# A change to a kernel

A Trainium2 kernel in raw Bass for eight cores. Each change is traced through the code before it is run; then its result is given, and at the end why.

## The inputs

From the reference program:

~~~python
D_MODEL = 1024
BATCH = 1
SEQ = 512
DEPTH = 1
CTX_LEN = 256
GRID_W = 64
A_HEADS = 8
A_DH = 64
A_DV = 2 * A_DH
A_WIDTH = A_HEADS * A_DV
H_HEADS = 8
H_DK = 128
H_DV = 128
H_WIDTH = H_HEADS * H_DV
CHUNK = 64
Q_BLOCK = 128
ROPE_BASE = 10000.0
EPS = 1e-6
IN_COLS = (
    ("attn_k", A_HEADS * 2 * A_DH),
    ("attn_v", A_WIDTH),
    ("hgrn_i", H_WIDTH),
    ("hgrn_f_fwd", H_HEADS * H_DK),
    ("hgrn_f_bwd", H_HEADS * H_DK),
    ("attn_q", A_HEADS * 2 * A_DH),
    ("hgrn_q", H_HEADS * H_DK),
    ("attn_z", A_WIDTH),
    ("hgrn_z", H_WIDTH),
    ("merge_gate", 2 * D_MODEL),
)
IN_WIDTH = (4 * A_HEADS * A_DH + A_WIDTH + H_WIDTH + 3 * H_HEADS * H_DK
            + A_WIDTH + H_WIDTH + 2 * D_MODEL)
kernel_name = "hybrid_diffattn_hgrn2_dit_layer"
_drawn_inputs = setup_inputs
def setup_inputs(seed: int = 0) -> dict:
    key = jax.random.key(seed)
    ks = jax.random.split(key, 24)
    D = D_MODEL
    def nrm(k, shape, s):
        return jax.random.normal(k, shape, jnp.float32) * s
    return {
        "x": nrm(ks[0], (BATCH, SEQ, D), 1.0),
        "c": nrm(ks[1], (BATCH, D), 1.0),
        "ctx": nrm(ks[2], (BATCH, CTX_LEN, D), 1.0),
        "c_ctx": nrm(ks[3], (D,), 1.0),
        "w_mod": nrm(ks[4], (DEPTH, D, 3 * D), D ** -0.5),
        "b_mod": nrm(ks[5], (DEPTH, 3 * D), 0.02),
        "norm_gain": 1.0 + nrm(ks[6], (DEPTH, D), 0.02),
        "w_in": nrm(ks[7], (DEPTH, D, IN_WIDTH), D ** -0.5),
        "q_norm_gain": 1.0 + nrm(ks[8], (DEPTH, A_DH), 0.02),
        "k_norm_gain": 1.0 + nrm(ks[9], (DEPTH, A_DH), 0.02),
        "lambda_q1": nrm(ks[10], (DEPTH, A_DH), 0.1),
        "lambda_k1": nrm(ks[11], (DEPTH, A_DH), 0.1),
        "lambda_q2": nrm(ks[12], (DEPTH, A_DH), 0.1),
        "lambda_k2": nrm(ks[13], (DEPTH, A_DH), 0.1),
        "subln_gain": 1.0 + nrm(ks[14], (DEPTH, A_DV), 0.02),
        "hgrn_lb_fwd": nrm(ks[15], (DEPTH + 1, H_HEADS * H_DK), 0.5),
        "hgrn_lb_bwd": nrm(ks[16], (DEPTH + 1, H_HEADS * H_DK), 0.5),
        "hgrn_norm_gain": 1.0 + nrm(ks[17], (DEPTH, H_DV), 0.02),
        "w_br_attn": nrm(ks[18], (DEPTH, A_WIDTH, D), A_WIDTH ** -0.5),
        "w_br_hgrn": nrm(ks[19], (DEPTH, H_WIDTH, D), H_WIDTH ** -0.5),
        "w_out": nrm(ks[20], (DEPTH, D, D), D ** -0.5),
    }
def setup_inputs(seed=0):
    import zlib
    import numpy as np
    out = dict(_drawn_inputs(seed))
    spreads = {}
    factors = {'b_mod': 3.099,
     'norm_gain': 7.153,
     'q_norm_gain': 8.0,
     'k_norm_gain': 8.0,
     'lambda_q1': 8.0,
     'lambda_q2': 4.428,
     'subln_gain': 8.0,
     'hgrn_lb_fwd': 8.0,
     'hgrn_lb_bwd': 8.0,
     'hgrn_norm_gain': 8.0}
    for name, (base, spread) in spreads.items():
        noise = np.random.default_rng([zlib.crc32(name.encode()), seed]).standard_normal(out[name].shape)
        drawn = base * np.exp(spread * noise) if base else spread * noise
        out[name] = jnp.asarray(drawn.astype(out[name].dtype))
    for name, factor in factors.items():
        out[name] = (out[name] * factor).astype(out[name].dtype)
    return out
~~~

## The kernel

This version passes the check below. Parts that the changes do not touch are left out, as marked.

~~~python
from contextlib import ExitStack
import concourse.bass as bass
from concourse import mybir
F32 = mybir.dt.float32
F32R = mybir.dt.float32r
I32 = mybir.dt.int32
ALU = mybir.AluOpType
ACT = mybir.ActivationFunctionType
AX = mybir.AxisListType
CORES = 8
P = 128
D = 1024
KB = D // P
# ... lines 14 to 16 left out
TOK = TL // CORES
# ... lines 18 to 20 left out
HEADS = 8
DH = 64
HO = HEADS * TOK
LEVELS = 6
UC = 256
RING = 3
SLOTS = 3
# ... lines 28 to 35 left out
for _n, _w in (("cc", 2 * KB), ("bm", 3 * KB), ("ng", KB), ("lb", 4 * HEADS), ("parts", 2), ("ident", P),
               ("gH", 1), ("gA", 1), ("gq", 1), ("gk", DH), ("sel", TOK), ("cosl", 4 * DH), ("sinl", 4 * DH),
               ("coso", TOK), ("sino", TOK), ("pairs", P), ("rot", P), ("mf", NEAR), ("mb", NEAR)):
    SMALL[_n] = slice(_at, _at + _w)
    _at += _w
SMALL_COLS = _at
SMALL_FIRST = SMALL["gH"].start
# ... lines 43 to 51 stand in the diff
        steps.append(what)
        while waiting:
            steps.append(("join",) + waiting.pop())
    def product():
        what = next(own)
        step("own", *what)
        waiting.append(what)
# ... lines 59 to 84 left out
    steps.append(("join",) + waiting.pop())
    return steps
STEPS = first_steps()
UNITS = list(MOD)
for _s in STEPS:
    if _s[0] in ("f", "b"):
        UNITS.append(_s)
    elif _s[0] == "own":
        UNITS.append(_s[1:])
# ... lines 94 to 122 stand in the diff
    def __call__(self, ins):
        self.n += 1
        ins.then_inc(self.sem, 1)
        self.eng.wait_ge(self.sem, self.n)
def hybrid_layer(nc, a, out):
    with ExitStack() as ctx:
        def sem(name):
            return ctx.enter_context(nc.semaphore(name))
        top = [(nc.sbuf_base + 63) // 64 * 64]
        def place(name, shape, dt=F32, offset=None):
            size = 4
            for d in shape[1:]:
                size *= d
            if offset is None:
                offset = top[0]
                top[0] += (size + 31) // 32 * 32
            return nc.alloc_sbuf_tensor_at(name, shape, dt, offset=offset)
        small = place("small", [P, SMALL_COLS])
        masks = place("masks", [TOK, LEVELS + 1, TOK], I32)
        wraw = [place(f"wraw{i}", [P, KB, UC]) for i in range(RING)]
# ... lines 143 to 151 stand in the diff
        modT = place("modT", [P, 2 * KB, 2])
        gatev = place("gatev", [P, KB])
        lbd = place("lbd", [P, 2, HEADS])
# ... lines 155 to 157 left out
        epsv, lamv, gqs, gAs, lame = (vecs[:, 0:1], vecs[:, 1:2], vecs[:, 2:3], vecs[:, 3:4], vecs[:, 4:6])
# ... lines 159 to 168 left out
        HT = top[0]
# ... lines 170 to 177 left out
        wraw_tail = place("wraw_tail", [P, KB, UC], offset=HT + 16384)
# ... lines 179 to 184 left out
        scans = top[0]
        KF_N, KB_N = NEAR + TC, NEAR + FAR + TC
        kf = place("kf", [P, 2, KF_N])
# ... lines 188 to 193 stand in the diff
        rotp = place("rotp", [P, 2 * UC], offset=scans + 12288)
        assert scans + 14336 <= top[0]
        ATh = place("ATh", [P, TILES, HO], F32R, offset=scans)
# ... lines 197 to 199 left out
        yHL = place("yHL", [P, KB, 2, TOK], F32R, offset=top[0] - 4096)
        A0 = top[0]
        AT = place("AT", [P, TILES, HO])
# ... lines 203 to 209 stand in the diff
        mH = place("mH", [P, HO], offset=A0 + 6144)
        yAL = place("yAL", [P, KB, 2, TOK], F32R, offset=A0 + 8192)
        mixQ = place("mixQ", [P, HO])
# ... lines 213 to 217 left out
        mHL = place("mHL", [P, KB, 2, TOK], F32R, offset=top[0] - 6144)
        KT = top[0]
        xt = place("xt", [P, TILES, D])
        qsq, qroot, qu, qcos, qsin, qr = (place(n, [P, HO], offset=KT + 2048 * i) for i, n in enumerate(
            ("qsq", "qroot", "qu", "qcos", "qsin", "qr")))
        gate_f = place("gate_f", [P, 2, HO], offset=KT + 12288)
# ... lines 224 to 234 stand in the diff
        cc = c["cc"].rearrange("p (k c) -> p k c", c=2)
        PS = ctx.enter_context(nc.psum_tensor("PS", [P, 8, 512], F32))
        ps = [PS[:, i, :] for i in range(8)]
        def two(i):
            return PS[:, i:i + 2, :].rearrange("p a b -> p (a b)")
# ... lines 240 to 247 stand in the diff
        dve_chain, act_chain, pool_chain = sem("dve_chain"), sem("act_chain"), sem("pool_chain")
# ... lines 249 to 263 left out
        u_ready, kn_ready = sem("u_ready"), sem("kn_ready")
# ... lines 265 to 271 stand in the diff
        gv_ready, o_copied = sem("gv_ready"), sem("o_copied")
        oss_ready, oroot_ready = sem("oss_ready"), sem("oroot_ready")
        y_ready, yh_ready, yl_ready = sem("y_ready"), sem("yh_ready"), sem("yl_ready")
# ... lines 275 to 283 left out
        def h_wait(eng, k):
            eng.wait_ge(h_lo, k + 1)
        def raw_wait(eng, n):
            eng.wait_ge(raw_in[RAW[n]], 16 * RAW[:n + 1].count(RAW[n]))
        def index(*unit):
            return UNITS.index(unit)
        def split_index(*unit):
            return SPLIT.index(index(*unit))
# ... lines 292 to 299 stand in the diff
                eng.wait_ge(kblk_ready, 3 * u + 3)
            elif what in ("f", "b"):
                eng.wait_ge(f_ready if what == "f" else b_ready, u + 1)
            else:
# ... lines 304 to 309 stand in the diff
            sp.dma_start(small[:, 0:SMALL_FIRST], a["small"][:, 0:SMALL_FIRST]).then_inc(small_in, 16)
            def tokens_load(i):
                sp.dma_start(xt[:, 2 * i:2 * i + 2, :],
                             a["tokens"][2 * i * P:(2 * i + 2) * P, :].rearrange("(t p) d -> p t d", p=P)
                             ).then_inc(x_in[i], 16)
            for n in range(len(UNITS)):
# ... lines 316 to 318 left out
                if before is not None:
                    if before in SPLIT:
                        lo_wait(sp, SPLIT.index(before))
                    elif before in PLAIN:
                        sp.wait_ge(plain_used, PLAIN.index(before) + 1)
# ... lines 324 to 330 stand in the diff
                    sp.dma_start(masks[:], a["masks"]).then_inc(masks_in, 16)
                    sp.dma_start(lamq[:], a["lam"].rearrange("p (i d) -> p i d", d=DH)).then_inc(lam_in, 16)
                if UNITS[n] == ("v", 0):
                    sp.wait_ge(hk_ready, 2 * TILES)
                    sp.dma_start(xo[:], a["x_own"]).then_inc(xo_in, 16)
            for i, ks in enumerate((slice(0, 6), slice(6, KB))):
                sp.wait_ge(out_ready, i + 1)
                sp.dma_start(out[:, ks, :],
                             mT[:].rearrange("p (k t) -> p k t", k=KB)[:, ks, :]).then_inc(out_done[i], 16)
            for i in range(2):
                sp.wait_ge(out_done[i], 16)
        @block.tensor
        def _(pe):
            mm = nc.tensor.matmul
# ... lines 345 to 348 left out
            def product(what, u, both):
                o = OWN.index((what, u))
                m = split_index(what, u)
                if (what, u) == ("hq", 0):
                    pe.wait_ge(own_ready, 1)
                lo_wait(pe, m)
                if o >= 2:
                    pe.wait_ge(prod_copied, o - 1)
                dst = ps[3 + o % 2][:, 0:UC]
                for k in range(KB):
                    mm(dst, both(k), split_buffer(m)[:, 0, k, :], start=(k == 0), stop=False)
                    last = mm(dst, both(k), split_buffer(m)[:, 1, k, :], start=False, stop=(k == KB - 1))
                last.then_inc(prod_ready, 1)
            def mod_product(u):
# ... lines 363 to 367 left out
                dst = ps[3 + o % 2][0:4, 0:UC]
# ... lines 369 to 373 left out
            def mod_join(u):
                o = OWN.index(("mod", u))
                pair = o // 2
                pe.wait_ge(prod_copied, o + 1)
                if pair >= 2:
                    pe.wait_ge(mod_final, pair - 1)
                rows = slice(0, 4)
                for cb in range(2):
                    j = 2 * (2 * (o % 2) + cb)
                    last = mm(ps[2 if pair % 2 else 7][:, j:j + 2], prod[rows, o % 2, cb * P:(cb + 1) * P],
                              c["parts"][rows, :], start=True, stop=True)
                last.then_inc(joined, 1)
# ... lines 386 to 406 stand in the diff
                              start=True, stop=True)
                last.then_inc(joined, 1)
            def own_h(k):
                return hown[:, k, :, :].rearrange("p a t -> p (a t)")
            def scan_values(u):
                n = index("i", u)
                raw_wait(pe, n)
                if u == 0:
                    pe.wait_ge(own_free, FINISHED.index("i"))
                for cb in range(2):
                    o = slice((2 * u + cb) * TOK, (2 * u + cb + 1) * TOK)
                    for k in range(KB):
                        last = mm(ps[7][:, o], wraw[RAW[n]][:, k, cb * P:(cb + 1) * P], sumH[:, k, o],
# ... lines 420 to 437 stand in the diff
                w = split_buffer(split_index("f", h))
# ... lines 439 to 442 left out
            def first_gate(k):
                if k == 0:
                    lo_wait(pe, split_index("f", 0))
                h_wait(pe, k)
                gate_f_block(0, k)
            def gate_f_logits(h):
                lo_wait(pe, split_index("f", h))
# ... lines 450 to 463 left out
            def scan_scores(h):
# ... lines 465 to 471 left out
                for t in range(TILES):
                    rows = slice(TOK, P) if t == 0 else slice(0, P)
                    dst = ps[6][rows, t * TOK:(t + 1) * TOK]
# ... lines 475 to 578 left out
            for i in range(2 * TILES):
                t, part = divmod(i, 2)
# ... lines 581 to 583 left out
                for k in range(KB):
                    src = hT[:, k, part, t * P:(t + 1) * P].bitcast(F32)
# ... lines 586 to 588 left out
                    key_transposes(10 + (i == 9))
# ... lines 590 to 597 stand in the diff
                last.then_inc(sum_ready, 1)
            def scores(h):
# ... lines 600 to 603 left out
                mm(ps[b + 1][:, 0:T - 512], qbd[:, h, :], kT[:, h, 512:T], start=True, stop=True).then_inc(s_ready, 1)
# ... lines 605 to 617 left out
            for d in range(KB):
                if d > 0:
                    scores(d)
                if d == 6:
                    pe.wait_ge(own_free, FINISHED.index("gv"))
                    pe.wait_ge(gacc_ready, 4)
                    for u in range(4):
                        for cb in range(2):
                            last = mm(ps[7][:, 2 * u + cb:2 * u + cb + 1], gacc[:, u, cb * P:(cb + 1) * P],
                                      ones[:, 0:1], start=True, stop=True)
                    last.then_inc(gv_ready, 1)
# ... lines 629 to 641 stand in the diff
            scan_values(1)
            pe.wait_ge(wTh_ready, HEADS)
            pe.wait_ge(wTl_ready, HEADS)
            for d in range(KB):
                token_sums(d, KB + d, wTh, wTl)
# ... lines 647 to 675 stand in the diff
            f = nc.scalar.activation
            def split_hi(m):
                n = SPLIT[m]
                w = P if UNITS[n][0] in ("f", "b") else UC
# ... lines 680 to 686 stand in the diff
                    split_wait(act, m - (SLOTS if m < FIRST_TAIL else len(wtail)))
                f(split_buffer(m)[:, 0, :, 0:w], raw_unit(n), ACT.Copy).then_inc(hi_ready, 1)
# ... lines 689 to 692 left out
            def prod_copy(what, u):
                o = OWN.index((what, u))
                rows = slice(0, 4 if what == "mod" else P)
# ... lines 696 to 706 stand in the diff
                act.wait_ge(x_in[i], 16)
                for t in (2 * i, 2 * i + 1):
                    link(f(sqx[:], xt[:, t, :], ACT.Square, accum_out=ssx[:, t:t + 1]))
                act.sem_inc(ssx_ready, 1)
            def xT_copy(t):
                act.wait_ge(xT_ready, t + 1)
                f(xnT[:, :, 0, t * P:(t + 1) * P], two(5 * (t % 2)).rearrange("p (k t) -> p k t", k=KB),
                  ACT.Copy).then_inc(xT_last, 1)
            def modulate(k):
# ... lines 716 to 720 left out
                src = xnT[:, k, 0, :]
                f(htmp[:, k % 4, 0:TL], src[:, 0:TL], ACT.Identity, scale=modT[:, KB + k, 0:1], bias=modT[:, k, 0:1])
                f(htmp[:, k % 4, TL:T], src[:, TL:T], ACT.Identity, scale=modT[:, KB + k, 1:2],
                  bias=modT[:, k, 1:2]).then_inc(h_ready, 1)
# ... lines 725 to 855 left out
            for t in range(TILES):
# ... lines 857 to 862 left out
                if t >= 2 and t < 5:
                    at = slice(2 * t - 4, 2 * t - 2)
                    f(ATh[:, at, :], AT[:, at, :], ACT.Copy).then_inc(ATh_ready, 1)
            def softmax_exp(h):
# ... lines 867 to 871 left out
                act.sem_inc(exp_ready, 1)
            def sum_copy(n):
                act.wait_ge(sum_ready, n + 1)
                if n == KB:
                    act.wait_ge(s_ready, HEADS)
# ... lines 877 to 884 stand in the diff
                  ACT.Copy).then_inc(wTh_ready, 1)
            for d in range(KB):
                softmax_exp(d)
                sum_copy(d)
# ... lines 889 to 933 stand in the diff
            v = nc.vector
            def bc(ap, shape):
                return ap.to_broadcast(shape)
            def split_lo(m):
                n = SPLIT[m]
                w = P if UNITS[n][0] in ("f", "b") else UC
# ... lines 940 to 949 stand in the diff
            v.memset(qbd[:], 0.0)
# ... lines 951 to 953 left out
            v.tensor_tensor(lbd[:], lbs[:, :, 1, :], lbs[:, :, 0, :], ALU.subtract).then_inc(lb_ready, 1)
# ... lines 955 to 957 left out
            v.tensor_tensor(ccs[:, :, 1, :], cc, ccs[:, :, 0, :].bitcast(F32), ALU.subtract).then_inc(sc_ready, 1)
# ... lines 959 to 1030 left out
            v.tensor_scalar(gAs[:], c["gA"], 1.0 - LAM_INIT, None, ALU.mult)
# ... lines 1032 to 1073 left out
            def by_head(ap):
                return ap.rearrange("p (h t) -> p h t", h=HEADS)
            def maps(ap):
                return ap.rearrange("p (g d) -> p g d", d=DH)
            def finish(what):
                dve.wait_ge(zsig_ready, ("hq", "zH", "zA").index(what) + 1)
                dst = hq if what == "hq" else zg[what]
# ... lines 1081 to 1176 left out
                v.tensor_scalar(cmat[:, h % 2, :], c["sel"], coef[:, h:h + 1], None, ALU.mult).then_inc(c_ready, 1)
# ... lines 1178 to 1193 left out
            for d in range(KB):
# ... lines 1195 to 1202 left out
                    gate_sums(us, range(k + 1, k + 4))
                elif d == 6:
# ... lines 1205 to 1254 stand in the diff
                if bank == 7:
                    dve.wait_ge(xo_in, 16)
                v.tensor_tensor(y, y, xo[:, ks, :], ALU.add).then_inc(out_ready, 1)
        @block.gpsimd
        def _(pool):
            link = Chain(pool, pool_chain)
            g = nc.gpsimd
# ... lines 1262 to 1277 stand in the diff
                rsqrt(rrx[:, 2 * i:2 * i + 2], ssx[:, 2 * i:2 * i + 2], 1.0 / D, rrx_ready)
# ... lines 1279 to 1286 left out
            def levels_start():
                pool.wait_ge(kp_ready, HEADS)
# ... lines 1289 to 1294 left out
            def level_join(l):
# ... lines 1296 to 1307 left out
                pool.sem_inc(levels_ready, 1)
            def key_rsqrt(i):
                pool.wait_ge(ssn_ready, i + 1)
                if i >= 2:
# ... lines 1312 to 1325 stand in the diff
                    pool.wait_ge(tables_in, 16)
# ... lines 1327 to 1331 left out
            for i in range(TILES // 2):
                pool.wait_ge(ATh_ready, i + 1)
# ... lines 1334 to 1342 stand in the diff
    q = CORES - 1 - r if turned else r
    first = q * TOK
    after = np.arange(first + TOK, TL // 2)
# ... lines 1346 to 1358 left out
def shape_constants():
# ... lines 1360 to 1368 left out
    sel = (j[:, None] % TOK == i[None, :]).astype(np.float32)
# ... lines 1370 to 1373 left out
    return masks, np.eye(P, dtype=np.float32), pairs, sel, rot
# ... lines 1375 to 1385 left out
def kernel(x, c, ctx, c_ctx, w_mod, b_mod, norm_gain, w_in, q_norm_gain, k_norm_gain, lambda_q1, lambda_k1, lambda_q2,
# ... lines 1387 to 1391 left out
    def rows(v):
        return np.tile(np.asarray(v).reshape(1, -1), (P, 1))
    x, ctx, w_in = np.asarray(x)[0], np.asarray(ctx)[0], np.asarray(w_in)[0]
    masks, ident, pairs, sel, rot = shape_constants()
# ... lines 1396 to 1440 left out
~~~

## The check

Each version is built for the chip and then run in the instruction-level simulator with its race detector on. The run must end, and the outputs must be finite and agree with the reference within bounds. A version can fail by a data race, a semaphore race, a deadlock, NaN or inf, wrong values, a read of memory that it has not written, or a refusal by the build. The simulator fills memory that was never written with NaN and refuses most reads of bytes that still belong to an earlier tile.

## Change 1, to the kernel above

~~~diff
--- before.py
+++ after.py
@@ -43,9 +43,9 @@
 def units_of(*names):
     return [(m, u) for m in names for u in range(D // UC)]
 MOD = [("mod", u) for i in range(D // UC) for u in (i, D // UC + i)]
-TAIL = units_of("v", "wbh", "wba", "wo")
+TAIL = units_of("wbh", "wba", "wo")
 OWN = MOD + units_of("hq", "q", "zH", "zA", "gA", "gH") + TAIL
-FINISHED = ("hq", "q", "zH", "zA", "gA", "gH", "gv", "i", "wbh", "wba", "wo")
+FINISHED = ("hq", "q", "zH", "zA", "gA", "gH", "gv", "i", "wbh", "wo")
 def first_steps():
     steps, waiting, own = [], [], iter(units_of("hq", "q", "zH", "zA", "gA", "gH"))
     def step(*what):
@@ -94,29 +94,29 @@
     elif _s[0] == "k" and _s[1] % 3 == 0:
         UNITS.append(("k", _s[1] // 3))
 UNITS += units_of("gv", "i")
-UNITS += TAIL
+UNITS += [("v", 0), ("wbh", 0), ("v", 1), ("v", 2), ("wbh", 1), ("v", 3), ("wbh", 2), ("wbh", 3)]
+UNITS += units_of("wba", "wo")
 GATES = ("f", "b")
 PACKED = [n for n, (m, u) in enumerate(UNITS) if m not in GATES]
-PLAIN = [n for n, (m, u) in enumerate(UNITS) if m == "i"]
+SCAN = D // UC
+PLAIN = [n for n, (m, u) in enumerate(UNITS) if m in ("i", "v")]
 SPLIT = [n for n, (m, u) in enumerate(UNITS) if m in ("f", "b", "k") or (m, u) in OWN]
 FIRST_TAIL = SPLIT.index(UNITS.index(TAIL[0]))
-RAW = []
+HOME = {("v", 0): RING, ("wba", 0): RING + 2, ("wba", 1): RING + 1, ("wo", 1): RING + 2, ("wo", 2): RING + 1}
+HOME.update({_unit: RING + 1 for _unit in units_of("wbh")})
+RAW, _turn = [], 0
 for _n, _unit in enumerate(UNITS):
-    _t = _n - (len(UNITS) - len(TAIL))
     if _unit in MOD:
         RAW.append((0, 1, 2, RING)[_n % 4])
-    elif _t >= 0 and _t % 4 == 3:
-        RAW.append(RING if _t == 3 else RING + 1)
+    elif _unit in HOME:
+        RAW.append(HOME[_unit])
     else:
-        RAW.append((_n - len(MOD) - max(_t, 0) // 4) % RING)
+        RAW.append(_turn % RING)
+        _turn += 1
 BEFORE = [max((m for m in range(n) if RAW[m] == RAW[n]), default=None) for n in range(len(UNITS))]
-def lower_on_pool(m):
-    what, u = UNITS[SPLIT[m]]
-    if m >= FIRST_TAIL:
-        return m - FIRST_TAIL in (2, 6, 8, 13)
-    return False
-LOWER = {True: [m for m in range(len(SPLIT)) if lower_on_pool(m)],
-         False: [m for m in range(len(SPLIT)) if not lower_on_pool(m)]}
+UNIT_BANK = (6, 5, 0, 1)
+HALF_BANK = (6, 5)
+NORM_BANK = (2, 1)
 class Chain:
     def __init__(self, eng, sem):
         self.eng, self.sem, self.n = eng, sem, 0
@@ -143,9 +143,7 @@
         prod = place("prod", [P, 2, UC])
         qbd = place("qbd", [P, HEADS, P])
         hq = place("hq", [P, HO])
-        HOWN = top[0]
         hown = place("hown", [P, KB, 2, TOK], F32R)
-        prod_v = place("prod_v", [P, 2, 2 * UC], offset=HOWN)
         zg = {"zH": place("zH_out", [P, HO]), "zA": place("zA_out", [P, HO]), "gH": hq,
               "gA": small[:, SMALL["pairs"].start:SMALL["pairs"].start + HO]}
         ones = place("ones", [P, P])
@@ -188,6 +186,7 @@
         kb = place("kb", [P, 2, KB_N])
         keep = place("keep", [P, KB_N])
         cum = place("cum", [P, KB_N + 1])
+        wraw_scan = place("wraw_scan", [P, KB, UC], offset=scans)
         raw2 = place("raw2", [P, 2, 2, 2 * UC], offset=scans)
         unit_k = place("unit_k", [P, 2 * UC], offset=scans + 8192)
         cosp = place("cosp", [P, 2 * UC], offset=scans + 10240)
@@ -203,7 +202,7 @@
         ATl = place("ATl", [P, TILES, HO], F32R, offset=A0)
         rms_diag = place("rms_diag", [P, TILES, P], offset=A0)
         ccs = place("ccs", [P, KB, 2, 2], F32R, offset=A0 + 3072)
-        wraw += [place("wraw_more", [P, KB, UC], offset=A0 + 4096), wraw_tail]
+        wraw += [place("wraw_more", [P, KB, UC], offset=A0 + 4096), wraw_scan, wraw_tail]
         yH = place("yH", [P, HO], offset=A0)
         yA = place("yA", [P, HO], offset=A0 + 2048)
         mT = place("mT", [P, HO], offset=A0 + 4096)
@@ -224,11 +223,9 @@
         gate_k = place("gate_k", [P, 2, HO], offset=KT + 16384)
         gate_q = place("gate_q", [P, 2, HO], offset=KT + 20480)
         kT = place("kT", [P, HEADS, T], offset=KT)
-        sumA = [place(f"sumA{k}", [P, HEADS, 2, TOK], F32R, offset=o) for k, o in enumerate(
-            [KT + 4096 * i for i in range(4)] + [scans + 4096 * i for i in range(3)] + [HT + 40960])]
+        sumA = place("sumA", [P, KB, HO], offset=KT)
         sq = place("sq", [P, HO], offset=KT + 16384)
         root = place("root", [P, HO], offset=KT + 18432)
-        oS = place("oS", [P, HO], offset=KT + 20480)
         assert top[0] <= nc.sbuf_usable_end, (top[0], nc.sbuf_usable_end)
         c = {n: small[:, s] for n, s in SMALL.items()}
         ident = c["ident"]
@@ -240,8 +237,8 @@
         small_in, tables_in, masks_in, xo_in, lam_in = (sem("small_in"), sem("tables_in"), sem("masks_in"), sem("xo_in"),
                                                         sem("lam_in"))
         x_in = [sem(f"x_in{i}") for i in range(TILES // 2)]
-        raw_in = [sem(f"raw_in{i}") for i in range(RING + 2)]
-        hi_ready, lo_pool, lo_dve = sem("hi_ready"), sem("lo_pool"), sem("lo_dve")
+        raw_in = [sem(f"raw_in{i}") for i in range(RING + 3)]
+        hi_ready, lo_ready = sem("hi_ready"), sem("lo_ready")
         plain_used, gacc_ready = sem("plain_used"), sem("gacc_ready")
         prod_ready, prod_copied = sem("prod_ready"), sem("prod_copied")
         joined, own_free = sem("joined"), sem("own_free")
@@ -265,7 +262,7 @@
         kT_ready, kT_copied = sem("kT_ready"), sem("kT_copied")
         ATh_ready, ATl_ready = sem("ATh_ready"), sem("ATl_ready")
         hk_ready, hkh_copied, hkl_copied = sem("hk_ready"), sem("hkh_copied"), sem("hkl_copied")
-        sum_ready, sum_copied, sum_lower = sem("sum_ready"), sem("sum_copied"), sem("sum_lower")
+        sum_ready, sum_copied = sem("sum_ready"), sem("sum_copied")
         s_ready, max_ready, exp_ready, c_ready = sem("s_ready"), sem("max_ready"), sem("exp_ready"), sem("c_ready")
         wT_ready, wTh_ready = sem("wT_ready"), sem("wTh_ready")
         wTl_ready, zsig_ready = sem("wTl_ready"), sem("zsig_ready")
@@ -292,8 +289,7 @@
         def split_buffer(m):
             return wsplit[m % SLOTS] if m < FIRST_TAIL else wtail[(m - FIRST_TAIL) % len(wtail)]
         def lo_wait(eng, m):
-            pool = lower_on_pool(m)
-            eng.wait_ge(lo_pool if pool else lo_dve, LOWER[pool].index(m) + 1)
+            eng.wait_ge(lo_ready, m + 1)
         def split_wait(eng, m):
             what, u = UNITS[SPLIT[m]]
             if what == "k":
@@ -304,6 +300,14 @@
                 eng.wait_ge(prod_ready, OWN.index((what, u)) + 1)
         def own_wait(eng, what):
             eng.wait_ge(joined, OWN.index((what, 3)) + 1)
+        def half_columns(i):
+            return slice(i * HO // 2, (i + 1) * HO // 2)
+        def half_blocks(i):
+            return slice(i * KB // 2, (i + 1) * KB // 2)
+        def unit_columns(u):
+            return slice(u * HO // 4, (u + 1) * HO // 4)
+        def unit_blocks(u):
+            return slice(2 * u, 2 * u + 2)
         block = ctx.enter_context(nc.Block())
         @block.sync
         def _(sp):
@@ -324,7 +328,7 @@
                     else:
                         sp.wait_ge(gacc_ready, UNITS[before][1] + 1)
                 if RAW[n] >= RING and n >= len(MOD):
-                    sp.wait_ge(sum_ready, KB if RAW[n] == RING else 2 * KB)
+                    sp.wait_ge(sum_ready, 2 * KB if RAW[n] == RING + 2 else KB)
                 sp.dma_start(raw_unit(n).rearrange("p k c -> p (k c)"), unit_source(n)).then_inc(raw_in[RAW[n]], 16)
                 if UNITS[n] == ("f", 0):
                     sp.dma_start(small[:, SMALL_FIRST:], a["small"][:, SMALL_FIRST:]).then_inc(tables_in, 16)
@@ -386,21 +390,18 @@
             def join(what, u):
                 o = OWN.index((what, u))
                 pe.wait_ge(prod_copied, o + 1)
-                if what == "v":
-                    for cb in range(2):
-                        j = 2 * u + cb
-                        for part in range(2):
-                            last = mm(ps[6][:, j * TOK:(j + 1) * TOK],
-                                      prod_v[:, o % 2, (2 * cb + part) * P:(2 * cb + part + 1) * P], c["sel"],
-                                      start=(part == 0), stop=(part == 1))
-                    last.then_inc(joined, 1)
-                    return
                 if (what, u) == ("hq", 0):
                     pe.wait_ge(mod_final, 4)
                     pe.wait_ge(tables_in, 16)
+                elif what == "wba":
+                    for cb in range(2):
+                        last = mm(ps[UNIT_BANK[u]][:, cb * TOK:(cb + 1) * TOK], prod[:, o % 2, cb * P:(cb + 1) * P],
+                                  c["sel"], start=True, stop=True)
+                    last.then_inc(joined, 1)
+                    return
                 elif u == 0:
                     pe.wait_ge(own_free, FINISHED.index(what))
-                dst = ps[6 if (what, u) == ("wo", 3) else 7]
+                dst = ps[2 if (what, u) == ("wo", 3) else 7]
                 for cb in range(2):
                     j = 2 * u + cb
                     last = mm(dst[:, j * TOK:(j + 1) * TOK], prod[:, o % 2, cb * P:(cb + 1) * P], c["sel"],
@@ -420,18 +421,17 @@
                                   start=(k == 0), stop=(k == KB - 1))
                 last.then_inc(plain_used, 1)
             def attention_values(u):
-                o = OWN.index(("v", u))
-                m = split_index("v", u)
-                lo_wait(pe, m)
-                pe.wait_ge(prod_copied, o - 1)
+                n = index("v", u)
+                raw_wait(pe, n)
                 for cb in range(2):
-                    dst = ps[3 + o % 2][:, cb * UC:(cb + 1) * UC].rearrange("p (a c) -> p a c", a=2)
+                    o = slice((2 * u + cb) * TOK, (2 * u + cb + 1) * TOK)
+                    at = slice((2 * (u % 2) + cb) * TOK, (2 * (u % 2) + cb + 1) * TOK)
                     for k in range(KB):
                         if u == 0 and cb == 0:
-                            pe.wait_ge(sum_lower, k + 1)
-                        last = mm(dst, sumA[k][:, 2 * u + cb, :, :].rearrange("p a t -> p (a t)"),
-                                  split_buffer(m)[:, :, k, cb * P:(cb + 1) * P], start=(k == 0), stop=(k == KB - 1))
-                last.then_inc(prod_ready, 1)
+                            pe.wait_ge(sum_copied, KB + k + 1)
+                        last = mm(ps[HALF_BANK[u // 2]][:, at], wraw[RAW[n]][:, k, cb * P:(cb + 1) * P], sumA[:, k, o],
+                                  start=(k == 0), stop=(k == KB - 1))
+                last.then_inc(plain_used, 1)
             def gate_f_block(h, k):
                 def toks(part):
                     return hT[:, k, part, :].rearrange("p (a b) -> p a b", b=TC)[:, 0::2, :]
@@ -590,8 +590,6 @@
             def token_sums(d, n, wt_h, wt_l):
                 if n >= 2:
                     pe.wait_ge(sum_copied, n - 1)
-                if n >= KB + 2:
-                    pe.wait_ge(sum_lower, n - KB - 1)
                 for t in range(TILES):
                     last = mm3(ps[n % 2], hk[:, d, 0, t, :], hk[:, d, 1, t, :], wt_h[:, t, :], wt_l[:, t, :],
                                t == 0, t == TILES - 1)
@@ -629,13 +627,35 @@
                 token_sums(d, d, ATh, ATl)
                 if d > 0:
                     weights_T(d - 1)
-            def norm_sums(n):
-                pe.wait_ge(o_copied, n + 1)
+            def scan_norm():
+                pe.wait_ge(o_copied, 1)
                 mm(ps[2], ones[:], sq[:], start=True, stop=True).then_inc(oss_ready, 1)
-            def keep_clock(n):
-                for _ in range(n):
-                    mm(ps[5], yAL[:, 0, :, :].rearrange("p a t -> p (a t)"),
-                       yAL[:, 0:4, :, :].rearrange("p k a t -> p (k a t)"), start=True, stop=True)
+            def attention_norm(i):
+                pe.wait_ge(o_copied, 2 + i)
+                if i == 0:
+                    pe.wait_ge(oroot_ready, 1)
+                mm(ps[NORM_BANK[i]][:, 0:HO // 2], ones[:], sq[:, half_columns(i)],
+                   start=True, stop=True).then_inc(oss_ready, 1)
+            def tail_product(what, u, k0=0, k1=KB):
+                src = {"wbh": yHL, "wba": yAL, "wo": mHL}[what]
+                o = OWN.index((what, u))
+                m = split_index(what, u)
+                if k0 == 0:
+                    lo_wait(pe, m)
+                    pe.wait_ge(prod_copied, o - 1)
+                dst = ps[3 + o % 2][:, 0:UC]
+                for k in range(k0, k1):
+                    if what == "wbh" and u == 0 and k == 0:
+                        pe.wait_ge(yl_ready, 1)
+                    elif what == "wba" and u == 0 and k % 4 == 0:
+                        pe.wait_ge(yl_ready, 2 + k // 4)
+                    elif what == "wo" and u == 0 and k % 2 == 0:
+                        pe.wait_ge(yl_ready, 4 + k // 2)
+                    both = src[:, k, :, :].rearrange("p a t -> p (a t)")
+                    mm(dst, both, split_buffer(m)[:, 0, k, :], start=(k == 0), stop=False)
+                    last = mm(dst, both, split_buffer(m)[:, 1, k, :], start=False, stop=(k == KB - 1))
+                if k1 == KB:
+                    last.then_inc(prod_ready, 1)
             pe.wait_ge(sum_copied, KB)
             scan_values(0)
             weights_T(HEADS - 1)
@@ -647,29 +667,40 @@
                 if d in (1, 3):
                     scan_values(d // 2 + 2)
                 if d == 5:
-                    norm_sums(0)
-            for u in range(4):
-                attention_values(u)
-                if u > 0:
-                    join("v", u - 1)
-            join("v", 3)
-            pe.wait_ge(yl_ready, 1)
-            for u in range(4):
-                product("wbh", u, lambda k: yHL[:, k, :, :].rearrange("p a t -> p (a t)"))
-                if u == 0:
-                    norm_sums(1)
-                else:
-                    join("wbh", u - 1)
+                    scan_norm()
+            tail_product("wbh", 0)
+            attention_values(0)
+            join("wbh", 0)
+            attention_values(1)
+            attention_values(2)
+            attention_norm(0)
+            attention_values(3)
+            tail_product("wbh", 1, 0, 4)
+            attention_norm(1)
+            tail_product("wbh", 1, 4, KB)
+            tail_product("wbh", 2)
+            join("wbh", 1)
+            tail_product("wbh", 3)
+            join("wbh", 2)
+            tail_product("wba", 0)
             join("wbh", 3)
-            for what, src, n in (("wba", yAL, 2), ("wo", mHL, 3)):
-                if what == "wo":
-                    keep_clock(16)
-                pe.wait_ge(yl_ready, n)
-                for u in range(4):
-                    product(what, u, lambda k: src[:, k, :, :].rearrange("p a t -> p (a t)"))
-                    if u > 0:
-                        join(what, u - 1)
-                join(what, 3)
+            tail_product("wba", 1)
+            join("wba", 0)
+            tail_product("wba", 2)
+            join("wba", 1)
+            tail_product("wba", 3)
+            join("wba", 2)
+            tail_product("wo", 0, 0, 4)
+            join("wba", 3)
+            tail_product("wo", 1, 0, 4)
+            tail_product("wo", 0, 4, KB)
+            tail_product("wo", 1, 4, KB)
+            tail_product("wo", 2)
+            join("wo", 0)
+            join("wo", 1)
+            tail_product("wo", 3)
+            join("wo", 2)
+            join("wo", 3)
         @block.scalar
         def _(act):
             link = Chain(act, act_chain)
@@ -680,7 +711,7 @@
                 raw_wait(act, n)
                 j = m - FIRST_TAIL
                 if j == 1:
-                    act.wait_ge(plain_used, len(PLAIN))
+                    act.wait_ge(plain_used, SCAN)
                 elif 0 <= j < len(wtail):
                     act.wait_ge(sum_ready, KB + {0: 3, 2: 6}.get(j, KB))
                 elif m >= SLOTS:
@@ -696,11 +727,7 @@
                 act.wait_ge(prod_ready, o + 1)
                 if o >= 2:
                     act.wait_ge(joined, o - 1)
-                if what == "v":
-                    dst, src = prod_v[:, o % 2, :], ps[3 + o % 2]
-                else:
-                    dst, src = prod[rows, o % 2, :], ps[3 + o % 2][rows, 0:UC]
-                f(dst, src, ACT.Copy).then_inc(prod_copied, 1)
+                f(prod[rows, o % 2, :], ps[3 + o % 2][rows, 0:UC], ACT.Copy).then_inc(prod_copied, 1)
             act.wait_ge(small_in, 16)
             f(modT[:, 0:KB, :], cc, ACT.Sigmoid).then_inc(sig_c, 1)
             def squares(i):
@@ -877,8 +904,7 @@
                 if n < KB:
                     f(sumH[:, n, :], ps[n % 2], ACT.Copy).then_inc(sum_copied, 1)
                 else:
-                    f(sumA[n - KB][:, :, 0, :], ps[n % 2].rearrange("p (h t) -> p h t", h=HEADS),
-                      ACT.Copy).then_inc(sum_copied, 1)
+                    f(sumA[:, n - KB, :], ps[n % 2], ACT.Copy).then_inc(sum_copied, 1)
             def wT_hi(h):
                 act.wait_ge(wT_ready, h + 1)
                 f(wTh[:, :, h * TOK:(h + 1) * TOK], ps[6][:, 0:TILES * TOK].rearrange("p (t q) -> p t q", q=TOK),
@@ -889,45 +915,73 @@
                 if d > 0:
                     wT_hi(d - 1)
             wT_hi(HEADS - 1)
-            def branch_copy(n, bank):
-                if n == 0:
-                    act.wait_ge(plain_used, len(PLAIN))
-                else:
-                    own_wait(act, "v")
-                f(sq[:], ps[bank], ACT.Square).then_inc(o_copied, 1)
-                f(oS[:], ps[bank], ACT.Copy)
-            def branch_root(n):
-                act.wait_ge(oss_ready, n + 1)
+            def scan_square():
+                act.wait_ge(plain_used, SCAN)
+                f(sq[:], ps[7], ACT.Square).then_inc(o_copied, 1)
+            def scan_root():
+                act.wait_ge(oss_ready, 1)
                 f(root[:], ps[2], ACT.Sqrt, scale=1.0 / P, bias=epsv[:, 0:1]).then_inc(oroot_ready, 1)
-            def upper(dst, src, n):
-                act.wait_ge(y_ready, n)
-                f(dst[:, :, 0, :], src[:].rearrange("p (k t) -> p k t", k=KB), ACT.Copy).then_inc(yh_ready, 1)
+            def scan_upper():
+                act.wait_ge(y_ready, 1)
+                f(yHL[:, :, 0, :], yH[:].rearrange("p (k t) -> p k t", k=KB), ACT.Copy).then_inc(yh_ready, 1)
+            def attention_square(i):
+                act.wait_ge(plain_used, SCAN + 2 * i + 2)
+                f(sq[:, half_columns(i)], ps[HALF_BANK[i]][:, 0:HO // 2], ACT.Square).then_inc(o_copied, 1)
+            def attention_root(i):
+                act.wait_ge(oss_ready, 2 + i)
+                f(root[:, half_columns(i)], ps[NORM_BANK[i]][:, 0:HO // 2], ACT.Sqrt, scale=1.0 / P,
+                  bias=epsv[:, 0:1]).then_inc(oroot_ready, 1)
+            def attention_upper(i):
+                act.wait_ge(y_ready, 2 + i)
+                f(yAL[:, half_blocks(i), 0, :], yA[:, half_columns(i)].rearrange("p (k t) -> p k t", t=TOK),
+                  ACT.Copy).then_inc(yh_ready, 1)
+            def merged_upper(u):
+                act.wait_ge(y_ready, 4 + u)
+                f(mHL[:, unit_blocks(u), 0, :], mT[:, unit_columns(u)].rearrange("p (k t) -> p k t", t=TOK),
+                  ACT.Copy).then_inc(yh_ready, 1)
+            def tail_hi(*unit):
+                split_hi(split_index(*unit))
             for d in range(KB):
                 sum_copy(KB + d)
                 if d == 2:
-                    split_hi(FIRST_TAIL)
+                    tail_hi("wbh", 0)
                 elif d == 4:
-                    branch_copy(0, 7)
-                    split_hi(FIRST_TAIL + 1)
+                    scan_square()
+                    tail_hi("wbh", 1)
                 elif d == 5:
-                    branch_root(0)
-                    split_hi(FIRST_TAIL + 2)
-            copies = {3: ["v0"], 4: ["v1"], 5: ["v2"], 6: ["v3"], 8: ["wbh1", "wbh2"], 9: ["wbh3"], 10: ["wba0"],
-                      11: ["wba1"], 13: ["wba2", "wba3"], 15: ["wo0", "wo1", "wo2", "wo3"]}
-            for j in range(3, len(TAIL)):
-                split_hi(FIRST_TAIL + j)
-                if j == 3:
-                    upper(yHL, yH, 1)
-                elif j == 7:
-                    branch_copy(1, 6)
-                    prod_copy("wbh", 0)
-                    branch_root(1)
-                elif j == 9:
-                    upper(yAL, yA, 2)
-                for unit in copies.get(j, ()):
-                    prod_copy(unit[:-1], int(unit[-1]))
-                if j == 13:
-                    upper(mHL, mT, 3)
+                    scan_root()
+                elif d == 6:
+                    scan_upper()
+                    tail_hi("wbh", 2)
+            tail_hi("wbh", 3)
+            prod_copy("wbh", 0)
+            tail_hi("wba", 0)
+            attention_square(0)
+            tail_hi("wba", 1)
+            attention_root(0)
+            attention_square(1)
+            attention_upper(0)
+            attention_root(1)
+            prod_copy("wbh", 1)
+            tail_hi("wba", 2)
+            prod_copy("wbh", 2)
+            attention_upper(1)
+            tail_hi("wba", 3)
+            prod_copy("wbh", 3)
+            tail_hi("wo", 0)
+            prod_copy("wba", 0)
+            tail_hi("wo", 1)
+            prod_copy("wba", 1)
+            merged_upper(0)
+            prod_copy("wba", 2)
+            merged_upper(1)
+            tail_hi("wo", 2)
+            prod_copy("wba", 3)
+            merged_upper(2)
+            merged_upper(3)
+            tail_hi("wo", 3)
+            for u in range(4):
+                prod_copy("wo", u)
         @block.vector
         def _(dve):
             link = Chain(dve, dve_chain)
@@ -940,10 +994,10 @@
                 dve.wait_ge(hi_ready, m + 1)
                 s = split_buffer(m)
                 v.tensor_tensor(s[:, 1, :, 0:w], raw_unit(n), s[:, 0, :, 0:w].bitcast(F32),
-                                ALU.subtract).then_inc(lo_dve, 1)
+                                ALU.subtract).then_inc(lo_ready, 1)
             def next_lo(*unit):
                 m = split_index(*unit) + SLOTS
-                if m < FIRST_TAIL and not lower_on_pool(m):
+                if m < FIRST_TAIL:
                     split_lo(m)
             v.memset(epsv[:], EPS)
             v.memset(ones[:], 1.0)
@@ -1205,50 +1259,71 @@
                     dve.wait_ge(gv_ready, 1)
                     v.tensor_tensor(gatev[:], ps[7][:, 0:KB], c["bm"][:, 2 * KB:3 * KB], ALU.add).then_inc(own_free, 1)
             wT_lo(HEADS - 1)
-            def branch_norm(n, dst, gain, z):
-                dve.wait_ge(oroot_ready, n + 1)
+            def scan_branch():
+                dve.wait_ge(oroot_ready, 1)
                 link(v.reciprocal(root[:], root[:]))
-                link(v.scalar_tensor_tensor(dst[:], oS[:], gain, root[:], ALU.mult, ALU.mult))
-                v.tensor_tensor(dst[:], dst[:], z[:], ALU.mult).then_inc(y_ready, 1)
-                if n == 0:
-                    dve.sem_inc(own_free, 1)
-            def lower(dst, src, n):
-                dve.wait_ge(yh_ready, n)
-                v.tensor_tensor(dst[:, :, 1, :], src[:].rearrange("p (k t) -> p k t", k=KB),
-                                dst[:, :, 0, :].bitcast(F32), ALU.subtract).then_inc(yl_ready, 1)
-            def sum_low(k):
-                dve.wait_ge(sum_copied, KB + k + 1)
-                v.tensor_tensor(sumA[k][:, :, 1, :], by_head(ps[k % 2]), sumA[k][:, :, 0, :].bitcast(F32),
-                                ALU.subtract).then_inc(sum_lower, 1)
-            first = FIRST_TAIL
-            for k in range(KB):
-                sum_low(k)
-                if k == 2:
-                    split_lo(first)
-                elif k == 4:
-                    split_lo(first + 1)
-                elif k == 5:
-                    branch_norm(0, yH, c["gH"], zg["zH"])
-            split_lo(first + 3)
-            lower(yHL, yH, 1)
-            for j in (4, 5, 7):
-                split_lo(first + j)
-            branch_norm(1, yA, gAs[:, 0:1], zg["zA"])
-            lower(yAL, yA, 2)
-            split_lo(first + 9)
-            own_wait(dve, "wbh")
-            v.tensor_tensor(mH[:], ps[7], zg["gH"][:], ALU.mult).then_inc(own_free, 1)
-            for j in (10, 11, 12):
-                split_lo(first + j)
-            own_wait(dve, "wba")
-            link(v.tensor_tensor(mT[:], ps[7], zg["gA"][:], ALU.mult))
-            dve.sem_inc(own_free, 1)
-            v.tensor_tensor(mT[:], mT[:], mH[:], ALU.add).then_inc(y_ready, 1)
-            lower(mHL, mT, 3)
-            for j in (14, 15):
-                split_lo(first + j)
-            for bank, ks in ((7, slice(0, 6)), (6, slice(6, KB))):
-                dve.wait_ge(joined, OWN.index(("wo", 3 if bank == 6 else 2)) + 1)
+                link(v.scalar_tensor_tensor(yH[:], ps[7], c["gH"], root[:], ALU.mult, ALU.mult))
+                dve.sem_inc(own_free, 1)
+                v.tensor_tensor(yH[:], yH[:], zg["zH"][:], ALU.mult).then_inc(y_ready, 1)
+            def scan_lower():
+                dve.wait_ge(yh_ready, 1)
+                v.tensor_tensor(yHL[:, :, 1, :], by_head(yH[:]), yHL[:, :, 0, :].bitcast(F32),
+                                ALU.subtract).then_inc(yl_ready, 1)
+            def attention_branch(i):
+                at = half_columns(i)
+                dve.wait_ge(oroot_ready, 2 + i)
+                link(v.reciprocal(root[:, at], root[:, at]))
+                link(v.scalar_tensor_tensor(yA[:, at], ps[HALF_BANK[i]][:, 0:HO // 2], gAs[:, 0:1], root[:, at],
+                                            ALU.mult, ALU.mult))
+                v.tensor_tensor(yA[:, at], yA[:, at], zg["zA"][:, at], ALU.mult).then_inc(y_ready, 1)
+            def attention_lower(i):
+                dve.wait_ge(yh_ready, 2 + i)
+                v.tensor_tensor(yAL[:, half_blocks(i), 1, :], yA[:, half_columns(i)].rearrange("p (k t) -> p k t", t=TOK),
+                                yAL[:, half_blocks(i), 0, :].bitcast(F32), ALU.subtract).then_inc(yl_ready, 1)
+            def scan_gated():
+                own_wait(dve, "wbh")
+                v.tensor_tensor(mH[:], ps[7], zg["gH"][:], ALU.mult).then_inc(own_free, 1)
+                dve.wait_ge(own_free, FINISHED.index("wbh") + 1)
+            def merge(u):
+                at = unit_columns(u)
+                dve.wait_ge(joined, OWN.index(("wba", u)) + 1)
+                link(v.tensor_tensor(mT[:, at], ps[UNIT_BANK[u]][:, 0:P], zg["gA"][:, at], ALU.mult))
+                v.tensor_tensor(mT[:, at], mT[:, at], mH[:, at], ALU.add).then_inc(y_ready, 1)
+            def merged_lower(u):
+                dve.wait_ge(yh_ready, 4 + u)
+                v.tensor_tensor(mHL[:, unit_blocks(u), 1, :], mT[:, unit_columns(u)].rearrange("p (k t) -> p k t", t=TOK),
+                                mHL[:, unit_blocks(u), 0, :].bitcast(F32), ALU.subtract).then_inc(yl_ready, 1)
+            def tail_lo(*unit):
+                split_lo(split_index(*unit))
+            tail_lo("wbh", 0)
+            tail_lo("wbh", 1)
+            scan_branch()
+            scan_lower()
+            tail_lo("wbh", 2)
+            tail_lo("wbh", 3)
+            tail_lo("wba", 0)
+            attention_branch(0)
+            tail_lo("wba", 1)
+            attention_lower(0)
+            attention_branch(1)
+            attention_lower(1)
+            tail_lo("wba", 2)
+            tail_lo("wba", 3)
+            scan_gated()
+            tail_lo("wo", 0)
+            merge(0)
+            merge(1)
+            merged_lower(0)
+            tail_lo("wo", 1)
+            merged_lower(1)
+            merge(2)
+            merge(3)
+            merged_lower(2)
+            merged_lower(3)
+            tail_lo("wo", 2)
+            tail_lo("wo", 3)
+            for bank, ks in ((7, slice(0, 6)), (2, slice(6, KB))):
+                dve.wait_ge(joined, OWN.index(("wo", 3 if bank == 2 else 2)) + 1)
                 y = by_head(mT[:])[:, ks, :]
                 link(v.tensor_tensor(y, by_head(ps[bank])[:, ks, :],
                                      bc(gatev[:, ks].unsqueeze(2), [P, ks.stop - ks.start, TOK]), ALU.mult))
@@ -1262,16 +1337,6 @@
             def rsqrt(dst, src, scale, done):
                 link(g.tensor_scalar(dst, src, scale, EPS, ALU.mult, ALU.add))
                 g.tensor_tensor(dst, dst, mhalf[:, 0:dst.shape[-1]], ALU.pow).then_inc(done, 1)
-            def split_lo(m):
-                n = SPLIT[m]
-                pool.wait_ge(hi_ready, m + 1)
-                s = split_buffer(m)
-                g.tensor_tensor(s[:, 1, :, :], wraw[RAW[n]][:], s[:, 0, :, :].bitcast(F32),
-                                ALU.subtract).then_inc(lo_pool, 1)
-            def next_lo(*unit):
-                m = split_index(*unit) + SLOTS
-                if m < FIRST_TAIL and lower_on_pool(m):
-                    split_lo(m)
             link(g.memset(mhalf[:], -0.5))
             for i in range(TILES // 2):
                 pool.wait_ge(ssx_ready, i + 1)
@@ -1312,14 +1377,10 @@
                     pool.wait_ge(u_ready, i - 1)
                 rsqrt(rrn[:, i % 2, :], ssn[:, i % 2, :], 1.0 / DH, rrn_ready)
             for what, *at in STEPS:
-                if what in ("f", "b", "own"):
-                    next_lo(what, *at) if what != "own" else next_lo(*at)
-                elif what == "k":
+                if what == "k":
                     if at[0] == 0:
                         levels_start()
                     key_rsqrt(*at)
-                    if at[0] % 3 == 2:
-                        next_lo("k", at[0] // 3)
                 elif what == "intra" and at[0] < LEVELS - 1:
                     level_join(at[0])
                 elif what == "qss":
@@ -1334,9 +1395,6 @@
                 at = slice(2 * i, 2 * i + 2)
                 g.tensor_tensor(ATl[:, at, :], AT[:, at, :], ATh[:, at, :].bitcast(F32),
                                 ALU.subtract).then_inc(ATl_ready, 1)
-            for m in range(FIRST_TAIL, len(SPLIT)):
-                if lower_on_pool(m):
-                    split_lo(m)
 def core_order(r):
     import numpy as np
     turned = r >= CORES // 2
~~~

### Trace

1. Hunks in order.
- Tables: `v` leaves TAIL, OWN and SPLIT and joins PLAIN; FINISHED loses `wba`; UNITS interleaves v with wbh; HOME/RAW use six raw buffers.
- SBUF: `prod_v` and `oS` go, `wraw_scan` is added at `scans`, and `sumA` becomes one F32 tile at KT.
- Semaphores: `lo_pool`/`lo_dve` become `lo_ready`, `sum_lower` goes, and `raw_in` has six entries.
- SP: the `sum_ready` thresholds by buffer.
- PE: `join`, `attention_values`, norms in halves, `tail_product`, new tail order.
- ACT and DVE: new tail order, with per-half and per-unit pieces.
- Pool: its splits are removed.

2. RAW by hand. After MOD come 8 f, 8 b, 24 own, 4 k, 4 gv and 4 i: 52 turns, so i0..i3 use buffers 0, 1, 2, 0. Then v0→3, v1→1, v2→2, v3→0, wbh0..3→4, wba0→5, wba1→4, wba2→1, wba3→2, wo0→0, wo1→5, wo2→4, wo3→1. BEFORE gives i1, i2, i3 for v1, v2, v3 (`plain_used` 2, 3, 4) and v1, v2, v3 for wba2, wba3, wo0 (6, 7, 8). PE emits i0..i3 then v0..v3, so these counts name the right reader. The remaining reuses from v0 on wait on `lo_ready`, after both ACT and DVE have read the raw bytes. No two loads of one buffer are in flight on one semaphore.

3. Does `wraw_scan` land on live bytes? It covers scans..+8192, inside ATh (12288 bytes). ATh is read by token sums 0..7, and SP waits `sum_ready >= KB`. Matmuls complete in program order per the Trainium skill's TensorE page, so the load is late enough. The old `sumA[4..6]` filled scans..+12288 while wTh/wTl were still being read, so those cannot sit there. Buffer 3 now takes v0 over ATl after the same count. `wraw_tail` keeps 2*KB. Closed.

4. v0 occupies A0+4096..+12288, shared with mT, mH and yAL. Is one of these written too early? The first yAL write is `attention_upper(0)`, needing `y_ready` 2, then `oroot_ready` 2, then `oss_ready` 2; PE raises that after `attention_values(2)`. mH and mT follow later joins. yH and yA lie below 4096. Ordered.

5. `sumA` is 8*512*4 = 16384 bytes at KT, ending where `sq` starts. Its first writer waits `s_ready >= HEADS`, so kT is no longer read. PE waits `sum_copied >= KB+k+1` for each k. `sumA[:, k, o]` with o = head*64 matches weight columns of head 2u+cb. Both operands are F32, as in `scan_values`.

6. `yHL` is now written by ACT at d == 6, before token sum 15 must end. Could it cover wTh or wTl? It is the 4096 bytes below A0; lines 197 to 199 are left out. kf..cum are placed directly at scans and `assert scans + 14336 <= top[0]` follows, so yHL starts at or above scans+10240, clear of `wraw_scan`. Whether something else is aliased there is not printed. `wraw_tail` at HT+16384 waiting for 2*KB fits the late-read weights being at HT. Nothing printed shows an overlap; small doubt remains.

7. PSUM, bank 7: `scan_square` reads it, then DVE reads it after `oroot_ready` 1, links, and raises `own_free` to 8. `join("wbh",0)` waits FINISHED.index = 8. `scan_gated` raises 9, and `wo` waits 9. The missing `wba` entry costs nothing because its join returns earlier.

8. Banks 6 and 5: attention values come after `wTh_ready` and `wTl_ready` reach 8, past all score readers. The wba joins into 6 and 5 follow wba0, where PE waited `yl_ready` 2 and 3, hence both branch reads. Bank 2: `attention_norm(0)` waits `oroot_ready` 1. Bank 1: `sum_copied` 16 precedes norm(1); its root read precedes `yl_ready` 3 and so join wba3. Join wba2 uses bank 0, last read by `sum_copy`. Bank 2 for wo3 follows root(0). wo0 and wo1 interleave in banks 3 and 4, so a start in one does not clear the other's bits.

9. `sq`: attention writes come after ACT waited `oss_ready` 1. `root`: ACT passed `y_ready` 1 before `attention_root(0)`, so DVE's reads are finished. DVE operands have one PSUM input each, and same-engine chains use `link`.

10. Deadlock suspicion. ACT runs `tail_hi("wba",1)` (j = 5) before `attention_square(1)`, and PE finishes wbh1 only after `attention_norm(1)`, which waits that square. With `len(wtail)` = 4, j = 5 would wait for wbh1: a cycle. With 5 it waits for wbh0, already copied. The list is left out. Clues: old sumA[7] was at HT+40960, exactly 16384 above the end of `wraw_tail` at HT+24576, room for one split buffer. The waits KB+3, KB+6 and KB+8 fit three 16384-byte pieces of a 49152-byte `hk`, and `plain_used` fits one over sumH. That makes four, the room at HT+24576 being the one over sumH, and the 16384 bytes at HT below `wraw_tail` fit a fifth. The new ACT order agrees: wba2, wba3, wo0, wo1 (j = 6..9) come right after copies of wbh1, wbh2, wbh3, wba0, exactly the products five earlier. The cycle is unlikely, though the length itself is unprinted.

11. Rest of the progress, with five. d == 4: wbh1's raw waits lo wbh0, whose hi was made at d == 2; v1 and v2 ahead of it on SP need `plain_used` 3, met at d == 1. d == 6: `y_ready` 1 needs lo wbh0, lo wbh1 and root, all earlier. PE's sum 15 needs `sum_copied` 14, already given. After the loop, wbh0 has o = 32; attention 0..2 follow, square(0), norm(0), root(0), attention 3, square(1), wbh1's first half, norm(1), root(1), wbh1's end. DVE's lo wba1 has its hi before branch(0)'s lower, so upper(0) and lower(0) proceed.

12. Late part: wba0 waits `prod_copied` 35 and yl 2, 3; merges need joins wba0 and wba1, both before wo0. wo0's first half needs yl 4, 5; ACT issues `merged_upper(0)` and (1), and DVE's lo wo1 uses a hi made before copy wba1. Join wba3 needs `prod_copied` 40, which ACT gives before `merged_upper(2)`. wo0's second half needs yl 6, 7, given by uppers 2, 3 without needing wo. wo2 waits `prod_copied` 41, after `tail_hi("wo",3)`, whose raw needs only lo wba2. No cycle.

13. Counter order: joins run wbh0..3, wba0..3, wo0..3; `prod_ready` fires wo0 before wo1; hi and lo run in the same unit order. Every `prod_copy` asks `joined >= o - 1`, its own slot's previous reader. Values: merge u reads columns 0..127 of its bank against mT columns 128u.., and wo3 in bank 2 lands at 384..511, read as blocks 6 and 7. `mT` is overwritten by the output only after wo products, past its upper and lower reads.

14. Forecast: it passes. The riskiest new access is the yAL write over v0's buffer, closed by `oss_ready` 2 following `attention_values(2)`. The residual risks are the unprinted `wtail` length, which could make a deadlock, and the unprinted placements near yHL.

Verdict before the run: it passes the check (chance of passing: 84 in 100).

### Result

The version passed the check. It also gave the right result on a Trainium2 chip.

## Why change 1 passed

A near version deadlocked:

~~~text
DeadlockException: Deadlock detected!
simulate(): machine quiescent with 5 timeline(s) still parked — deadlock:
  Core 0: PE waits for DVE, DVE waits for PE.
  Core 0: PE is stuck at I-3337 (EventSemaphore, just before kernel.py:655): yl_ready (Sem189) is 5 and must be >= 6. DVE I-5021 (TensorTensor, kernel.py:1294) would add 1, but comes 5 instructions after I-5016, where DVE is stuck; 1 more instruction would add to it.
  Core 0: DVE is stuck at I-5016 (EventSemaphore, just before kernel.py:1290): joined (Sem120) is 39 and must be >= 40. PE I-3344 (Matmult, kernel.py:398) would add 1, but comes 7 instructions after I-3337, where PE is stuck; 4 more instructions would add to it.
[cut]
~~~

From that version to this one:

~~~diff
--- before.py
+++ after.py
@@ -691,9 +691,9 @@
             tail_product("wba", 3)
             join("wba", 2)
-            tail_product("wo", 0, 0, 6)
+            tail_product("wo", 0, 0, 4)
             join("wba", 3)
-            tail_product("wo", 1, 0, 6)
-            tail_product("wo", 0, 6, KB)
-            tail_product("wo", 1, 6, KB)
+            tail_product("wo", 1, 0, 4)
+            tail_product("wo", 0, 4, KB)
+            tail_product("wo", 1, 4, KB)
             tail_product("wo", 2)
             join("wo", 0)
~~~

One place where a small edit breaks it is the split of `wo` on PE. `tail_product` waits, for `wo` unit 0 at each even k, on `yl_ready` of `4 + k // 2`: 4 at k = 0, 5 at k = 2, 6 at k = 4. DVE raises 6 in `merged_lower(2)`, which it issues after `merge(3)`. `merge(3)` waits `joined` for `("wba", 3)`: index 8 + 24 + 4 + 3 = 39, so a count of 40. PE gives that count in `join("wba", 3)`.

Here `tail_product("wo", 0, 0, 4)` stops before k = 4, so it needs only 4 and 5. `merged_lower(0)` and `merged_lower(1)` supply these, and they rest on the joins of wba 0 and 1, already issued. PE then reaches `join("wba", 3)`, and the second half finds 6 and 7 coming.

The near version has `tail_product("wo", 0, 0, 6)`, which meets k = 4 before that join. Its message shows exactly this: PE holds at `yl_ready` 5 for 6, DVE at `joined` 39 for 40, and PE's Matmult that would add to `joined` comes 7 instructions behind the wait. The message shows the rule at work: an engine holds at a wait until it is met, and what stands behind that wait in its program does not run.

The trace in hindsight. The forecast was right. Step 12 decided it: "wo0's first half needs yl 4, 5", the join of wba 3 next, then 6 and 7 for the second half. It did not spell out that `merge(3)` stands before `merged_lower(2)`, and step 14 named the yAL write over v0's buffer as riskiest instead.



Step 10 rested on the unprinted length of `wtail`, inferred as five; the run settles that no such deadlock occurs. Step 6 left open what lies near `yHL`; the pass leaves no fault there in the simulator, and the chip gave the right result.

To carry over. When a product is split around a join, list the wait at each k of the first part and follow each count through the other engine's program order, checking that none needs the join placed after that part.
